# A change to a kernel

A Trainium2 kernel in raw Bass. Each change is traced through the code before it is run; then its result is given, and at the end why.

## The inputs

From the reference program:

~~~python
D_MODEL = 2048
BATCH = 1
SEQ = 256
DEPTH = 1
BRANCH_W = D_MODEL // 2
N_BRANCHES = 3
CONV_A_WIDTH = 31
ATT_PATTERNS = ((128, 1), (512, 4), (2048, 16))
ATT_GROUPS = len(ATT_PATTERNS)
ATT_HEADS = 8
ATT_HEAD_DIM = BRANCH_W // ATT_HEADS
ATT_W = ATT_GROUPS * ATT_HEADS * ATT_HEAD_DIM
ATT_BLOCK = 128
CONV_C_WIDTH = 3
OFF_Q = 2 * BRANCH_W
OFF_K = OFF_Q + ATT_W
OFF_V = OFF_K + ATT_W
OFF_C = OFF_V + ATT_W
OFF_G = OFF_C + 3 * BRANCH_W
N_IN = OFF_G + N_BRANCHES * D_MODEL
MOE_EXPERTS = 64
MOE_TOPK = 8
MOE_GROUPS = 8
MOE_TOPK_GROUPS = 4
MOE_FFN = D_MODEL // 8
MOE_SHARED_FFN = MOE_FFN
MOE_ROUTED_SCALE = 2.5
MOE_BLOCK = 128
LN_EPS = 1e-5
NEG_INF = -1e30
kernel_name = "hybrid_gated_conformer_dilated_shortconv_moe"
_drawn_inputs = setup_inputs
def setup_inputs(seed: int = 0) -> dict:
    key = jax.random.key(seed)
    ks = jax.random.split(key, 21)
    L, D, F = DEPTH, D_MODEL, MOE_FFN
    beta = (8.0 * DEPTH) ** -0.25
    def nrm(k, shape, scale):
        return jax.random.normal(k, shape, jnp.float32) * scale
    return {
        "x": nrm(ks[0], (BATCH, SEQ, D), 1.0),
        "w_in": nrm(ks[1], (L, D, N_IN), D ** -0.5),
        "conv_a_w": nrm(ks[2], (L, CONV_A_WIDTH, BRANCH_W), CONV_A_WIDTH ** -0.5),
        "conv_a_b": nrm(ks[3], (L, BRANCH_W), 0.01),
        "ln_a_g": 1.0 + nrm(ks[4], (L, BRANCH_W), 0.01),
        "ln_a_b": nrm(ks[5], (L, BRANCH_W), 0.01),
        "conv_c_w": nrm(ks[6], (L, CONV_C_WIDTH, BRANCH_W), CONV_C_WIDTH ** -0.5),
        "w_branch": nrm(ks[7], (L, N_BRANCHES, BRANCH_W, D), BRANCH_W ** -0.5),
        "w_out": nrm(ks[8], (L, D, D), D ** -0.5 * beta),
        "ln1_g": 1.0 + nrm(ks[9], (L, D), 0.01),
        "ln1_b": nrm(ks[10], (L, D), 0.01),
        "router_w": nrm(ks[11], (L, D, MOE_EXPERTS), D ** -0.5),
        "router_bias": nrm(ks[12], (L, MOE_EXPERTS), 0.01),
        "w_gate": nrm(ks[13], (L, MOE_EXPERTS, D, F), D ** -0.5),
        "w_up": nrm(ks[14], (L, MOE_EXPERTS, D, F), D ** -0.5),
        "w_down": nrm(ks[15], (L, MOE_EXPERTS, F, D), F ** -0.5 * beta),
        "ws_gate": nrm(ks[16], (L, D, MOE_SHARED_FFN), D ** -0.5),
        "ws_up": nrm(ks[17], (L, D, MOE_SHARED_FFN), D ** -0.5),
        "ws_down": nrm(ks[18], (L, MOE_SHARED_FFN, D), MOE_SHARED_FFN ** -0.5 * beta),
        "ln2_g": 1.0 + nrm(ks[19], (L, D), 0.01),
        "ln2_b": nrm(ks[20], (L, D), 0.01),
    }
def setup_inputs(seed=0):
    import zlib
    import numpy as np
    out = dict(_drawn_inputs(seed))
    spreads = {}
    factors = {'conv_a_b': 3.419, 'ln_a_g': 4.488, 'ln_a_b': 10.77, 'ln2_g': 33.893, 'ln2_b': 33.377}
    for name, (base, spread) in spreads.items():
        noise = np.random.default_rng([zlib.crc32(name.encode()), seed]).standard_normal(out[name].shape)
        drawn = base * np.exp(spread * noise) if base else spread * noise
        out[name] = __import__('jax').numpy.asarray(drawn.astype(out[name].dtype))
    for name, factor in factors.items():
        out[name] = (out[name] * factor).astype(out[name].dtype)
    return out
~~~

## The kernel

This version passes the check below. Parts that the changes do not touch are left out, as marked.

~~~python
from contextlib import ExitStack
import concourse.bass as bass
from concourse import mybir
P = 128
F32 = mybir.dt.float32
F32R = mybir.dt.float32r
I32 = mybir.dt.int32
U32 = mybir.dt.uint32
ACT = mybir.ActivationFunctionType
ALU = mybir.AluOpType
AX_X = mybir.AxisListType.X
KB = 1024
# ... lines 13 to 26 left out
class Unit:
    def __init__(self, base, length, i, j):
        self.n = base + length * i + j
        self.ring = j % 4
        self.bank = j % 2
        self.half = j % 2
        self.raw = (j // 2) % 2
        self.raw_count = base // 4 + (length // 4) * i + j // 4 + 1
        self.bank_count = base // 2 + (length // 2) * i + j // 2
        self.first = isinstance(i, int) and base + length * i + j < 4
        self.first_bank = isinstance(i, int) and base + length * i + j < 2
def build(nc, x, w_in, conv_a_w, conv_a_b, ln_a_g, ln_a_b, conv_c_w, w_branch, w_out, ln1_g, ln1_b,
          router_w, router_bias, w_gate, w_up, w_down, ws_gate, ws_up, ws_down, ln2_g, ln2_b, out):
    DEPTH, D, N_IN = w_in.shape
    assert DEPTH == 1
    TOK = x.shape[1]
    TT = TOK // P
    KT = D // P
    C = conv_a_w.shape[2]
    CT = C // P
    TAPS_A = conv_a_w.shape[1]
    TAPS_C = conv_c_w.shape[1]
# ... lines 49 to 62 left out
    N_PAR = TAPS_A + 3 + TAPS_C
# ... lines 64 to 66 left out
    with ctx:
        base0 = -(-nc.sbuf_base // 32) * 32
        def at(name, shape, dt, kb):
            return nc.alloc_sbuf_tensor_at(name, shape, dt, offset=base0 + int(kb * KB))
        def sem(name):
            return ctx.enter_context(nc.semaphore(name))
        raw = [at(f"raw{r}", [P, 4096], F32, 16 * r) for r in range(2)]
        w_both = at("w_both", [P, 2, 4, 2048], F32R, 32)
        w_hi, w_lo = w_both[:, 0, :, :], w_both[:, 1, :, :]
        x_both = at("x_both", [P, 2, KT, TOK], F32R, 96)
        x_hi, x_lo = x_both[:, 0, :, :], x_both[:, 1, :, :]
        x_rows = at("x_rows", [P, TT, D], F32, 128)
        par_rows = at("par_rows", [N_PAR, C], F32, 144)
# ... lines 80 to 114 left out
        tok_no = tiny[:, 22:24]
        chunk_sum = tiny[:, 24:32].rearrange("p (a c) -> p a c", a=2)
        squares = tiny[:, 32:34]
# ... lines 118 to 123 stand in the diff
        ln_g = at("ln_g", [P, D], F32, 128)
        ln_b = at("ln_b", [P, D], F32, 136)
        ring = [at(f"ring{r}", [P, 2, 2048], F32, 16 * r) for r in range(RING)]
# ... lines 127 to 171 left out
        before = at("before", [P, P], F32, 205.75)
        ps_proj = [nc.alloc_psum_tensor(f"ps_proj{r}", [P, 512], F32) for r in range(2)]
        ps_s = [nc.alloc_psum_tensor(f"ps_s{r}", [P, 1024], F32) for r in range(2)]
        ps_t = nc.alloc_psum_tensor("ps_t", [P, 1024], F32)
        turn_ring = [ps_s[0][:, 0:512], ps_s[0][:, 512:1024]]
        x_ring = turn_ring + [ps_t[:, 0:512], ps_t[:, 512:1024]]
        turned_p = [ps_s[0][:, 512:1024], ps_t[:, 0:768]]
        attended = [ps_t[:, 768:768 + P], ps_t[:, 768 + P:768 + 2 * P]]
        y_bank = [ps_s[c // 2][:, c % 2 * 512:(c % 2 + 1) * 512] for c in range(4)]
# ... lines 181 to 187 stand in the diff
        x2 = x[0]
        out2 = out[0]
# ... lines 190 to 196 left out
        sh_up_v = ws_up.rearrange("e (p t) f -> e p (t f)", p=P)
        sh_down_v = ws_down.rearrange("e (t p) c -> e p t c", p=P)
        s_x = [sem(f"s_x{tt}") for tt in range(TT)]
# ... lines 200 to 205 stand in the diff
            "s_scored", "s_masked", "s_exp", "s_norm", "s_pturn", "s_pt", "s_av", "s_att"))
        s_asig, s_glu, s_conv, s_asum, s_acent, s_asq, s_avar, s_astd, s_anorm, s_aout = map(sem, (
            "s_asig", "s_glu", "s_conv", "s_asum", "s_acent", "s_asq", "s_avar", "s_astd", "s_anorm", "s_aout"))
        s_main, s_wmain, s_summed, s_gsig, s_chsum, s_cbsum, s_wsum, s_osum = map(sem, (
            "s_main", "s_wmain", "s_summed", "s_gsig", "s_chsum", "s_cbsum", "s_wsum", "s_osum"))
        s_ctap, s_gated, s_added, s_brhi, s_brlo, s_mhi, s_mlo = map(sem, (
            "s_ctap", "s_gated", "s_added", "s_brhi", "s_brlo", "s_mhi", "s_mlo"))
        s_xr, s_lnp, s_var, s_std, s_scaled = map(sem, (
            "s_xr", "s_lnp", "s_var", "s_std", "s_scaled"))
        s_hturn, s_tokact, s_tokdve, s_hhi, s_hlo, s_rw, s_logit, s_score, s_chosen, s_count, s_counted, s_tab, s_bias = map(
            sem, ("s_hturn", "s_tokact", "s_tokdve", "s_hhi", "s_hlo", "s_rw", "s_logit", "s_score", "s_chosen", "s_count",
                  "s_counted", "s_tab", "s_bias"))
        s_tokturn, s_shgu, s_shsig, s_shhid, s_shturn, s_shht, s_shd, s_shacc = map(sem, (
            "s_tokturn", "s_shgu", "s_shsig", "s_shhid", "s_shturn", "s_shht", "s_shd", "s_shacc"))
        s_w = [sem(f"s_w{r}") for r in range(RING)]
        s_jobw = [sem(f"s_jobw{r}") for r in range(RING)]
        s_unit, s_select, s_gathered, s_xt, s_wmm, s_slotw, s_sig, s_hidden, s_hturned, s_ht = map(sem, (
            "s_unit", "s_select", "s_gathered", "s_xt", "s_wmm", "s_slotw", "s_sig", "s_hidden", "s_hturned", "s_ht"))
        s_spread, s_spreadt, s_yhi, s_ylo, s_comb, s_acc = map(sem, (
            "s_spread", "s_spreadt", "s_yhi", "s_ylo", "s_comb", "s_acc"))
        s_ln2p, s_done, s_turned_par, s_par_t, s_jobs, s_jobsel = map(sem, (
            "s_ln2p", "s_done", "s_turned_par", "s_par_t", "s_jobs", "s_jobsel"))
        s_stats, s_eps, s_rowchunk, s_yhic, s_yloc, s_mean, s_square, s_root, s_again, s_jobdone = map(sem, (
            "s_stats", "s_eps", "s_rowchunk", "s_yhic", "s_yloc", "s_mean", "s_square", "s_root", "s_again", "s_jobdone"))
        s_out = [sem(f"s_out{tt}") for tt in range(TT)]
        s_shifted = [sem(f"s_shifted{tt}") for tt in range(TT)]
        s_pool, s_dve = map(sem, ("s_pool", "s_dve"))
        def seg(name, n, length, base):
            return {"name": name, "n": n, "len": length, "base": base, "unroll": name in ("aval", "cc")}
        segs, units = [], 0
# ... lines 236 to 242 left out
        def chunk(name, i, c):
            if name in ("qk0", "v0", "qk1", "v1"):
                first = {"qk": 0, "v0": 6, "v1": 6}[name if name in ("v0", "v1") else "qk"]
                col = OFF_Q + first * C + i * C + int(name[-1]) * (C // 2) + c * 256
            elif name == "aval":
                col = i * 512 + c * 256
            elif name == "agate":
                col = C + i * 512 + c * 256
            elif name in ("cb", "cc", "ch"):
                col = OFF_C + ("cb", "cc", "ch").index(name) * C + i * 512 + c * 256
            elif name == "gb" and c < 4:
                col = OFF_G + i * (D // 2) + c * 256
            elif name == "gb":
                return w_branch_v[:, bass.ds((i // 2) * CT, CT), bass.ds((i % 2) * (D // 2) + (c - 4) * 512, 512)]
            else:
                return w_out_v[:, :, bass.ds(i * 512 + c * 256, 256)]
            return w_in_v[:, :, bass.ds(col, 256)]
        def wide(name, j):
            return name == "gb" and j >= 8
        def raw_half(u, w):
            if w:
                return raw[u.raw][:, :].rearrange("p (t c) -> p t c", t=CT)[:, :, u.half * 256:u.half * 256 + 256]
# ... lines 265 to 273 stand in the diff
        MAINS_BEFORE = {"qk0": 0, "v0": 24, "aval": 36, "qk1": 44, "v1": 68, "cc": 80}
        def mains(name, i, j):
            return MAINS_BEFORE[name] + 4 * i + j + 1
        def wide_out(u):
            return [ps_s[1], ps_t][u.bank][:, :].rearrange("p (h a c) -> p h a c", h=2, a=2)
        def stream(eng, per_unit, evacuate, after):
            prev = None
            for s in segs:
                def body(i, s=s, prev=prev):
                    for j in range(s["len"]):
                        u = Unit(s["base"], s["len"], i, j)
# ... lines 285 to 293 stand in the diff
                            evacuate(s["name"], i - 1, jj, Unit(s["base"], s["len"], i - 1, jj))
                        elif prev is not None:
                            jj = prev["len"] + j - 3
                            evacuate(prev["name"], prev["n"] - 1, jj, Unit(prev["base"], prev["len"], prev["n"] - 1, jj))
# ... lines 298 to 310 left out
        LAST_OUT = KT // 4 - 1
# ... lines 312 to 330 left out
        def evacuated(eng, name):
            for r in range(2):
                eng.wait_ge(s_ev[r], at_seg[name]["base"] // 2)
# ... lines 334 to 349 left out
        block = ctx.enter_context(nc.Block())
        @block.sync
# ... lines 352 to 361 stand in the diff
                            dst = raw[u.raw][:, :].rearrange("p (t c) -> p t c", t=CT)
                        else:
# ... lines 364 to 369 stand in the diff
                sp.wait_ge(s_lo, units - 2 + 2 * n)
                sp.dma_start(ring[n][:, :, :].rearrange("p a m -> p (a m)"),
                             v[0:1, :, :].rearrange("e p m -> (e p) m")).then_inc(s_w[n], 16)
            sp.wait_ge(s_mm, units)
            sp.dma_start(ring[2][:, :, :], sh_down_v[0]).then_inc(s_w[2], 16)
# ... lines 375 to 378 left out
            def load_quad(q):
                for k in range(2):
                    p = 2 * q + k
                    for j in range(6):
                        n = N_SHARED + 6 * p + j
                        if not (isinstance(n, int) and n < RING):
                            sp.wait_ge(s_unit, n - RING + 1)
# ... lines 386 to 389 left out
            def load_job(i):
                e = [sp.value_load(job_expert[0:1, bass.ds(2 * i + a, 1)], min_val=0, max_val=E - 1) for a in range(2)]
                for j in range(6):
                    sp.wait_ge(s_unit, N_SHARED + 6 * (PAIRS + i) + j - RING + 1)
# ... lines 394 to 400 left out
            for tt in range(TT):
                for half in range(2):
                    cols = slice(half * (D // 2), (half + 1) * (D // 2))
                    sp.wait_ge(s_out[tt], half + 1)
# ... lines 405 to 407 left out
        def _(pool):
# ... lines 409 to 424 left out
            for j in range(CT):
                pool.wait_ge(s_asig, j + 1)
                row = a_pad[:, j, TAPS_A - 1:]
                pool.tensor_tensor(row, row, a_sig[j % 2][:, :], ALU.mult).then_inc(s_glu, 1)
            pool.wait_ge(s_conv, CT * TAPS_A)
            pool.memset(c_pad[:, :, 0:TAPS_C - 1], 0.0).then_inc(s_const, 1)
# ... lines 431 to 433 left out
            def add_branch(i, k):
                w = 4 * i + k
                pool.wait_ge(s_gated, w + 1)
                if not (isinstance(w, int) and w == 0):
                    pool.wait_ge(s_added, w)
                m = merged[:, bass.ds((i % 2) * CT + 2 * k, 2), :]
                pool.tensor_tensor(m, m, gated[k % 2][:, :, :], ALU.add).then_inc(s_added, 1)
# ... lines 441 to 445 left out
            pool.wait_ge(s_mm, BASE_OUT)
            pool.dma_start(acc[:, :, :], x2.rearrange("(a p) c -> p a c", p=P)).then_inc(s_xr, 16)
            pool.wait_ge(s_mlo, 4)
# ... lines 449 to 455 left out
            pool.affine_select(out=before[:, :], in_=before[:, :], compare_op=ALU.is_ge, fill=0.0, base=-1,
                               pattern=[[1, P]], channel_multiplier=-1).then_inc(s_tab, 1)
            pool.wait_ge(s_comb, 8 * QUADS)
            pool.dma_start(ln2_gt[:, :], ln2_g.to_broadcast([P, D])).then_inc(s_ln2p, 16)
# ... lines 460 to 481 stand in the diff
                    both = q_k[:, bass.ds(i, 1), j, :]
                    act.wait_ge(s_mm, u.n + 1)
                    nc.scalar.activation(both.rearrange("p a c -> p (a c)"), main, ACT.Copy).then_inc(s_main, 1)
                elif name in ("v0", "v1"):
# ... lines 486 to 492 stand in the diff
                    if j == 0 and isinstance(i, int):
                        act.wait_ge(s_const, 4)
                    act.wait_ge(s_mm, u.n + 1)
                    nc.scalar.activation(dst, main, ACT.Copy).then_inc(s_main, 1)
                elif name == "agate":
                    act.wait_ge(s_summed, 4 * i + j + 1)
                    nc.scalar.activation(a_sig[j % 2][:, :], a_sig[j % 2][:, :], ACT.Sigmoid).then_inc(s_asig, 1)
                elif name == "cc":
                    if j == 0 and isinstance(i, int):
                        act.wait_ge(s_const, 6)
                    dst = c_pad[:, bass.ds(4 * i + j, 1), TAPS_C - 1:].rearrange("p a c -> p (a c)")
                    act.wait_ge(s_mm, u.n + 1)
                    nc.scalar.activation(dst, main, ACT.Copy).then_inc(s_main, 1)
                elif name == "gb" and j < 8:
                    act.wait_ge(s_summed, CT * (i + 1) + j + 1)
                    nc.scalar.activation(gates[:, j, :], gates[:, j, :], ACT.Sigmoid).then_inc(s_gsig, 1)
                elif name == "gb":
                    w = 4 * i + j - 8
                    if not (isinstance(w, int) and w < 2):
                        act.wait_ge(s_added, w - 1)
                    act.wait_ge(s_mm, u.n + 1)
                    nc.scalar.activation(gated[j % 2][:, :, :], wide_out(u)[:, :, 0, :], ACT.Copy).then_inc(s_wmain, 1)
# ... lines 515 to 521 left out
            def take_probs(half, head):
                for r in range(2):
# ... lines 524 to 527 left out
                    nc.scalar.activation(p_t[r][:, :, :],
                                         turned_p[r][:, 0:3 * (r + 1) * P].rearrange("p (a b) -> p a b", b=P),
                                         ACT.Copy).then_inc(s_pt, 1)
            def take_values(half, head):
                act.wait_ge(s_av, HALF * half + head + 1)
                for r in range(2):
                    nc.scalar.activation(branch[:, 1, HALF * half + head, r * P:(r + 1) * P], attended[r],
                                         ACT.Copy).then_inc(s_att, 1)
            def attend(half, w):
                if 7 <= w < 7 + HALF:
                    take_values(half, w - 7)
                if 6 <= w < 6 + HALF:
                    take_probs(half, w - 6)
                if 5 <= w < 5 + HALF:
# ... lines 542 to 560 stand in the diff
                if name == "gb" and j == 6:
                    if first:
                        act.wait_ge(s_aout, CT)
                        evacuated(act, "gb")
# ... lines 565 to 573 stand in the diff
            act.dma_start(rw[:, :, :], router_w[0].rearrange("(p t) e -> p t e", p=P)).then_inc(s_rw, 16)
            def root(tt):
                act.wait_ge(s_var, tt + 1)
                nc.scalar.activation(std[:, tt:tt + 1], var_eps[:, tt:tt + 1], ACT.Sqrt).then_inc(s_std, 1)
            def turn_rows(tt):
                act.wait_ge(s_shifted[tt], 1)
                nc.scalar.activation(h_turn[:, tt, :].rearrange("p (t q) -> p t q", t=KT),
                                     acc[:, tt, :].rearrange("p (q t) -> p t q", t=KT), ACT.Copy).then_inc(s_hturn, 1)
            def take_tokens(n):
                act.wait_ge(s_tokturn, n + 1)
                tt, t = n // 4, n % 4 * 4
                nc.scalar.activation(xt[:, t:t + 4, tt * P:(tt + 1) * P],
                                     tok_bank[n].rearrange("p (t c) -> p t c", t=4), ACT.Copy).then_inc(s_tokact, 1)
            def round_rows(tt):
                act.wait_ge(s_hturn, tt + 1)
                nc.scalar.activation(h_hi[:, tt, :], h_turn[:, tt, :], ACT.Copy).then_inc(s_hhi, 1)
# ... lines 590 to 657 left out
            def one_job(i):
                for t in range(4):
                    act.wait_ge(s_gathered, job_tokens(i) + t + 1)
                    nc.scalar.activation(xt[:, 4 * t:4 * t + 4, 0:2 * SLOTS], swing[t % 2].rearrange("p (a c) -> p a c", a=4),
                                         ACT.Copy).then_inc(s_xt, 1)
# ... lines 663 to 666 left out
                for half in range(2):
                    nc.scalar.activation(y_hi[0][:, half * 1024:(half + 1) * 1024], y_half[half][:, :],
                                         ACT.Copy).then_inc(s_yhi, 1)
# ... lines 670 to 679 left out
        def _(dve):
# ... lines 681 to 689 left out
            for n in range(8):
                dve.wait_ge(s_xhi, n + 1)
                tt, t = n // 4, n % 4 * 4
                nc.vector.tensor_tensor(x_lo[:, t:t + 4, tt * P:(tt + 1) * P],
                                        x_ring[n % 4].rearrange("p (t c) -> p t c", t=4),
# ... lines 695 to 703 stand in the diff
                dve.wait_ge(s_mm, u.n - j + last_order.index(j) + 1 if last else u.n + 1)
                ps = ps_proj[u.bank]
                rest = ps[:, TOK:2 * TOK]
                both_sums = ps[:, :].rearrange("p (a c) -> p c a", a=2)
                if name in ("qk0", "qk1"):
                    both = q_k[:, bass.ds(i, 1), j, :].rearrange("p a c -> p (a c)")
                    dve.wait_ge(s_main, mains(name, i, j))
                    nc.vector.tensor_tensor(both, rest, both, ALU.add).then_inc(s_ev[u.bank], 1)
                elif name in ("v0", "v1"):
# ... lines 713 to 719 stand in the diff
                    dve.wait_ge(s_main, mains(name, i, j))
                    nc.vector.tensor_tensor(dst, rest, dst, ALU.add).then_inc(s_ev[u.bank], 1)
                elif name == "agate":
                    n = 4 * i + j
                    if not (isinstance(n, int) and n < 2):
# ... lines 725 to 727 left out
                    dve.sem_inc(s_ev[u.bank], 1)
                elif name == "cc":
                    dst = c_pad[:, bass.ds(4 * i + j, 1), TAPS_C - 1:].rearrange("p a c -> p (a c)")
                    dve.wait_ge(s_main, mains(name, i, j))
                    nc.vector.tensor_tensor(dst, rest, dst, ALU.add).then_inc(s_ev[u.bank], 1)
                elif name == "ch":
# ... lines 734 to 738 left out
                    nc.vector.tensor_reduce(y, both_sums, AX_X, ALU.add).then_inc(s_ev[u.bank], 1)
                    dve.wait_ge(s_ev[u.bank], u.bank_count + 1)
                    dst = c_pad[:, bass.ds(n, 1), TAPS_C - 1:].rearrange("p a c -> p (a c)")
                    nc.vector.tensor_tensor(dst, y, dst, ALU.mult).then_inc(s_chsum, 1)
                    dve.wait_ge(s_chsum, n + 1)
                    for k in range(TAPS_C):
# ... lines 745 to 751 left out
                        dve.wait_ge(s_ctap, n * TAPS_C + k + 1)
                elif name == "cb":
# ... lines 754 to 759 left out
                    nc.vector.tensor_reduce(a_sig[j % 2][:, :], both_sums, AX_X, ALU.add).then_inc(s_ev[u.bank], 1)
                    dve.wait_ge(s_ev[u.bank], u.bank_count + 1)
                    nc.vector.tensor_tensor(y, a_sig[j % 2][:, :], y, ALU.mult).then_inc(s_cbsum, 1)
                elif name == "out":
# ... lines 764 to 770 stand in the diff
                    nc.vector.tensor_tensor(cols, sums[:, 2 * P:4 * P], cols, ALU.add).then_inc(s_ev[u.bank], 1)
                    if last and j >= 2:
                        dve.wait_ge(s_ev[0], units // 2)
                        if j == 3:
                            dve.wait_ge(s_ev[1], units // 2)
                        nc.vector.bn_stats(stats[:, j % 2, i, :], acc[:, j % 2, 512 * i:512 * i + 512]).then_inc(s_stats, 1)
                    elif not last and j == 3:
                        for r in range(2):
                            dve.wait_ge(s_ev[r], u.bank_count + 1)
# ... lines 780 to 782 left out
                elif not wide(name, j):
                    if j == 0 and not (isinstance(i, int) and i == 0):
                        dve.wait_ge(s_gated, 4 * i)
                    elif j == 0:
                        dve.wait_ge(s_aout, CT)
# ... lines 788 to 790 left out
                    dve.sem_inc(s_ev[u.bank], 1)
                else:
# ... lines 793 to 798 left out
                    dve.sem_inc(s_ev[u.bank], 1)
                    if k == 0:
                        dve.wait_ge(s_gsig, CT * (i + 1))
# ... lines 802 to 838 left out
            def after(name, i, j):
                first = isinstance(i, int) and i == 0
# ... lines 841 to 856 left out
                if first and j == 3 and name == "ch":
                    dve.wait_ge(s_asum, 1)
                    nc.vector.tensor_scalar(a_mean[:, :], ps_s[0][:, 0:TOK], 1.0 / C, None, ALU.mult).then_inc(s_dve, 1)
                    dve.wait_ge(s_dve, dve_done(1))
                    nc.vector.tensor_tensor(branch[:, 0, :, :], branch[:, 0, :, :],
                                            a_mean[:, :].unsqueeze(1).to_broadcast([P, CT, TOK]),
                                            ALU.subtract).then_inc(s_acent, 1)
                if first and j == 3 and name == "cb":
# ... lines 865 to 870 stand in the diff
                    nc.vector.tensor_tensor(branch[:, 0, :, :], branch[:, 0, :, :],
                                            a_mean[:, :].unsqueeze(1).to_broadcast([P, CT, TOK]),
                                            ALU.mult).then_inc(s_anorm, 1)
                if name == "gb" and j == 6:
                    dve.wait_ge(s_brhi, i + 1)
# ... lines 876 to 883 stand in the diff
                                                ALU.subtract).then_inc(s_mlo, 1)
            def step(ins, k=1):
# ... lines 886 to 908 left out
            def leave_rows(tt):
                dve.wait_ge(s_hhi, tt + 1)
                nc.vector.tensor_tensor(h_lo[:, tt, :], h_turn[:, tt, :], h_hi[:, tt, :].bitcast(F32),
                                        ALU.subtract).then_inc(s_hlo, 1)
# ... lines 913 to 1015 left out
            def select_job(i):
                dve.wait_ge(s_spread, QUADS + i)
                for a in range(2):
                    e = dve.value_load(job_expert[0:1, bass.ds(2 * i + a, 1)], min_val=0, max_val=E - 1)
                    first = dve.value_load(job_first[0:1, bass.ds(2 * i + a, 1)], min_val=0, max_val=TOK)
# ... lines 1021 to 1124 left out
        def _(pe):
            pe.wait_ge(s_const, 2)
            for n in range(8):
# ... lines 1128 to 1131 left out
                    pe.wait_ge(s_xlo, n - 3)
                for k in range(4):
                    ins = pe.transpose(x_ring[n % 4][:, k * P:(k + 1) * P], x_rows[:, tt, (t + k) * P:(t + k + 1) * P],
# ... lines 1135 to 1147 stand in the diff
                hi, lo = tiles(w_hi, u, w), tiles(w_lo, u, w)
                if w:
                    if j == 8:
                        pe.wait_ge(s_brlo, i + 1)
                    for half in range(2):
                        sums = wide_out(u)[:, half, :, :]
                        cols = slice(half * P, (half + 1) * P)
                        for t in range(CT):
                            pe.matmul(sums, hi[:, t, cols], branch_both[:, :, t, :], start=(t == 0), stop=False)
                            ins = pe.matmul(sums[:, 0, :], lo[:, t, cols], branch_hi[:, t, :], start=False,
                                            stop=(t == CT - 1))
                elif by_pair(name):
# ... lines 1160 to 1173 stand in the diff
                    sums = ps_proj[u.bank]
                    for t in range(KT):
                        pe.matmul(sums[:, :], hi[:, t, :], x_both[:, :, t, :], start=(t == 0), stop=False)
                        ins = pe.matmul(sums[:, 0:TOK], lo[:, t, :], x_hi[:, t, :], start=False, stop=(t == KT - 1))
                ins.then_inc(s_mm, 1)
# ... lines 1179 to 1205 left out
                ins.then_inc(s_av, 1)
            def channel_sum(src, col):
                for c in range(CT):
# ... lines 1209 to 1222 stand in the diff
                    if 3 <= w < 3 + HALF:
                        if w == 3:
                            evacuated(pe, name)
# ... lines 1226 to 1228 left out
                if name == "ch" and w == 0:
                    pe.wait_ge(s_conv, CT * TAPS_A)
# ... lines 1231 to 1237 left out
            for s in segs:
                name = s["name"]
                for i in range(s["n"] if s["unroll"] else 1):
                    for j in range(s["len"]):
                        before_unit(name, 4 * i + j)
                        multiply(name, i, j, Unit(s["base"], s["len"], i, j))
                        after_unit(name, 4 * i + j)
                if not s["unroll"]:
                    with pe.Fori(1, s["n"] - (name == "out")) as i:
                        for j in range(s["len"]):
# ... lines 1248 to 1256 stand in the diff
                for t in range(KT):
                    tok = slice(tt * P, (tt + 1) * P)
                    pe.matmul(sums, merged_hi[:, t, tok], both[:, :, :, t, :], start=(t == 0), stop=False)
                    ins = pe.matmul(sums[:, 0:2 * P], merged_lo[:, t, tok], hi[:, :, t, :], start=False, stop=(t == KT - 1))
                ins.then_inc(s_mm, 1)
            def turn_tokens(tt):
                pe.wait_ge(s_shifted[tt], 1)
                rows = acc[:, tt, :].rearrange("p (q t) -> p t q", t=KT)
                for n in range(4 * tt, 4 * tt + 4):
                    t = n % 4 * 4
                    for k in range(4):
                        ins = pe.transpose(tok_bank[n][:, k * P:(k + 1) * P], rows[:, t + k, :], ident[:, :])
# ... lines 1269 to 1274 stand in the diff
            def shared_in(n, tt):
                w = ring[n][:, :, :].rearrange("p a m -> p (a m)")
                for t in range(KT):
                    ins = pe.matmul(ps_proj[tt][:, n * F:(n + 1) * F], xt[:, t, tt * P:(tt + 1) * P],
                                    w[:, t * F:(t + 1) * F], start=(t == 0), stop=(t == KT - 1))
                return ins
# ... lines 1281 to 1287 stand in the diff
            for r in range(2):
# ... lines 1289 to 1296 stand in the diff
            pe.wait_ge(s_tab, 2)
            count = lambda k: swing[1][:, k * E:(k + 1) * E]
# ... lines 1299 to 1306 left out
            def gather_part(q, first, n=4):
                for t in range(first, first + n):
                    if t >= 2 and t != 5:
                        pe.wait_ge(s_xt, 8 * q + (t - 1 if t < 4 else t - (1 if t < 6 else 1)))
# ... lines 1311 to 1316 left out
            def slot_weights(q):
                pe.wait_ge(s_xt, 8 * q + 7)
# ... lines 1319 to 1327 left out
            pe.wait_ge(s_xt, 3)
# ... lines 1329 to 1333 left out
            pe.wait_ge(s_xt, 4)
            gather_part(0, 4, 1)
            pe.wait_ge(s_shht, 1)
# ... lines 1337 to 1346 stand in the diff
                ins.then_inc(s_shd if tt else s_unit, 1)
            def gate_up(p, j, k, landed, count):
                pe.wait_ge(landed, count)
                w = ring[unit_slot(j)]
                for t in range(KT // 2):
# ... lines 1352 to 1365 left out
            def down(p, j, landed, count, by_chunk=False, more=False):
                pe.wait_ge(landed, count)
# ... lines 1368 to 1539 left out
~~~

## The check

Each version is built for the chip and then run in the instruction-level simulator with its race detector on. The run must end, and the outputs must be finite and agree with the reference within bounds. A version can fail by a data race, a semaphore race, a deadlock, NaN or inf, wrong values, a read of memory that it has not written, or a refusal by the build. The simulator fills memory that was never written with NaN and refuses most reads of bytes that still belong to an earlier tile.

## Change 1, to the kernel above

~~~diff
--- before.py
+++ after.py
@@ -118,6 +118,7 @@
         minus_mean = tiny[:, 34:36]
         row_total = tiny[:, 36:38]
         eps = tiny[:, 38:39]
+        w_last = at("w_last", [P, 2, 2, 2048], F32R, 160)
         merged_hi = at("merged_hi", [P, KT, TOK], F32R, 96)
         merged_lo = at("merged_lo", [P, KT, TOK], F32R, 112)
         acc = at("acc", [P, TT, D], F32, 144)
@@ -181,7 +182,7 @@
         y_half = [ps_s[0], ps_s[1]]
         swing = [ps_t[:, 0:512], ps_t[:, 512:1024]]
         shared_bank = [ps_proj[0][:, :], ps_proj[1][:, :], swing[0], swing[1]]
-        tok_bank = y_bank[2:] + swing + y_bank
+        tok_bank = swing[:1] + y_bank[2:] + swing[1:] + y_bank
         last_bank = swing + [ps_proj[0][:, :], ps_proj[1][:, :]]
         def gather_swing(t):
             return t % 2 if t < 4 else (t + 1) % 2
@@ -200,6 +201,7 @@
         s_par, s_const, s_residue, s_turned, s_xhi, s_xlo = map(sem, (
             "s_par", "s_const", "s_residue", "s_turned", "s_xhi", "s_xlo"))
         s_raw = [sem(f"s_raw{r}") for r in range(2)]
+        s_raw_first, s_hi_first, s_lo_first = map(sem, ("s_raw_first", "s_hi_first", "s_lo_first"))
         s_hi, s_lo, s_mm = map(sem, ("s_hi", "s_lo", "s_mm"))
         s_ev = [sem(f"s_ev{r}") for r in range(2)]
         s_scored, s_masked, s_exp, s_norm, s_pturn, s_pt, s_av, s_att = map(sem, (
@@ -265,9 +267,26 @@
             return raw[u.raw][:, :].rearrange("p (t c) -> p t c", t=KT)[:, :, u.half * P:u.half * P + P]
         def tiles(ring, u, w):
             return ring[:, u.ring, :].rearrange("p (t c) -> p t c", t=CT if w else KT)
+        def is_first_unit(u):
+            return isinstance(u.n, int) and u.n == 0
+        def in_first_pair(u):
+            return isinstance(u.n, int) and u.n < 2
+        def in_last_pair(u):
+            return isinstance(u.n, int) and u.n >= units - 2
+        def split_hi(u, w):
+            if in_last_pair(u):
+                return w_last[:, 0, u.half, :].rearrange("p (t c) -> p t c", t=KT)
+            return tiles(w_hi, u, w)
+        def split_lo(u, w):
+            if in_last_pair(u):
+                return w_last[:, 1, u.half, :].rearrange("p (t c) -> p t c", t=KT)
+            return tiles(w_lo, u, w)
+        K_HALVES = (slice(0, KT // 2), slice(KT // 2, KT))
         def by_pair(name):
             return name in ("v0", "v1", "out")
-        def pair_out(j):
+        def pair_out(name, j):
+            if name in ("v0", "v1"):
+                return ps_s[j // 2][:, 512 * (j % 2):512 * (j % 2) + 512]
             if j // 2 == 0:
                 return ps_s[0][:, 512 * (j % 2):512 * (j % 2) + 512]
             return ps_proj[j % 2][:, :]
@@ -285,9 +304,10 @@
                         per_unit(s["name"], i, j, u)
                         if j >= 3:
                             if s["name"] == "out" and isinstance(i, int) and i == LAST_OUT:
-                                evacuate(s["name"], i - 1, 3, Unit(s["base"], s["len"], i - 1, 3))
+                                for jj in (2, 3):
+                                    evacuate(s["name"], i - 1, jj, Unit(s["base"], s["len"], i - 1, jj))
                             evacuate(s["name"], i, j - 3, Unit(s["base"], s["len"], i, j - 3))
-                        elif s["name"] == "out" and isinstance(i, int) and i == LAST_OUT and j == 2:
+                        elif s["name"] == "out" and isinstance(i, int) and i == LAST_OUT and j >= 1:
                             pass
                         elif not (isinstance(i, int) and i == 0):
                             jj = s["len"] + j - 3
@@ -352,10 +372,22 @@
         def _(sp):
             for tt in range(TT):
                 sp.dma_start(x_rows[:, tt, :], x2[tt * P:(tt + 1) * P, :]).then_inc(s_x[tt], 16)
+            def load_parameters():
+                row = 0
+                for v, k in ((conv_a_w[0, 0:16], 16), (conv_a_w[0, 16:TAPS_A], TAPS_A - 16), (conv_a_b, 1), (ln_a_g, 1),
+                             (ln_a_b, 1), (conv_c_w[0], TAPS_C)):
+                    sp.dma_start(par_rows[row:row + k, :], v).then_inc(s_par, 16)
+                    row += k
             for s in segs:
                 def body(i, s=s):
                     for c in range(s["len"] // 2):
                         u = Unit(s["base"], s["len"], i, 2 * c)
+                        if is_first_unit(u):
+                            whole = raw[u.raw][:, :].rearrange("p (t c) -> p t c", t=KT)
+                            for h, landed in enumerate((s_raw_first, s_raw[u.raw])):
+                                part = slice(h * (KT // 2), (h + 1) * (KT // 2))
+                                sp.dma_start(whole[:, part, :], chunk(s["name"], i, c)[:, part, :]).then_inc(landed, 16)
+                            continue
                         if not u.first:
                             sp.wait_ge(s_lo, u.n - 2)
                         if s["name"] == "gb" and c >= 4:
@@ -364,6 +396,8 @@
                             dst = raw[u.raw][:, :].rearrange("p (t c) -> p t c", t=KT)
                         sp.dma_start(dst, chunk(s["name"], i, c)).then_inc(s_raw[u.raw], 16)
                 body(0)
+                if s["name"] == "qk0":
+                    load_parameters()
                 with sp.Fori(1, s["n"]) as i:
                     body(i)
             for n, v in enumerate((sh_gate_v, sh_up_v)):
@@ -460,22 +494,27 @@
             pool.dma_start(ln2_bt[:, :], ln2_b.to_broadcast([P, D])).then_inc(s_ln2p, 16)
         @block.scalar
         def _(act):
-            row = 0
-            for v, k in ((conv_a_w[0], TAPS_A), (conv_a_b, 1), (ln_a_g, 1), (ln_a_b, 1), (conv_c_w[0], TAPS_C)):
-                act.dma_start(par_rows[row:row + k, :], v).then_inc(s_par, 16)
-                row += k
             for n in range(8):
                 act.wait_ge(s_turned, n + 1)
                 tt, t = n // 4, n % 4 * 4
                 nc.scalar.activation(x_hi[:, t:t + 4, tt * P:(tt + 1) * P],
                                      x_ring[n % 4].rearrange("p (t c) -> p t c", t=4), ACT.Copy).then_inc(s_xhi, 1)
             def split(name, i, j, u):
+                if is_first_unit(u):
+                    act.wait_ge(s_raw_first, 16)
+                    for v in (u, Unit(0, 4, 0, 1)):
+                        nc.scalar.activation(tiles(w_hi, v, False)[:, K_HALVES[0], :], raw_half(v, False)[:, K_HALVES[0], :],
+                                             ACT.Copy).then_inc(s_hi_first, 1)
                 if u.half == 0:
                     act.wait_ge(s_raw[u.raw], 16 * u.raw_count)
-                if not u.first:
+                if in_first_pair(u):
+                    nc.scalar.activation(tiles(w_hi, u, False)[:, K_HALVES[1], :], raw_half(u, False)[:, K_HALVES[1], :],
+                                         ACT.Copy).then_inc(s_hi, 1)
+                    return
+                if not u.first and not in_last_pair(u):
                     act.wait_ge(s_mm, u.n - 3)
                 w = wide(name, j)
-                nc.scalar.activation(tiles(w_hi, u, w), raw_half(u, w), ACT.Copy).then_inc(s_hi, 1)
+                nc.scalar.activation(split_hi(u, w), raw_half(u, w), ACT.Copy).then_inc(s_hi, 1)
             def evacuate(name, i, j, u):
                 main = ps_proj[u.bank][:, 0:TOK]
                 if name in ("qk0", "qk1"):
@@ -486,7 +525,7 @@
                     m = j // 2 * 2
                     dst = v_rows[:, bass.ds(i, 1), m:m + 2, j % 2, :].rearrange("p a h c -> p (a h) c")
                     act.wait_ge(s_mm, u.n + 1)
-                    nc.scalar.activation(dst, pair_out(j)[:, 0:2 * P].rearrange("p (h c) -> p h c", h=2),
+                    nc.scalar.activation(dst, pair_out(name, j)[:, 0:2 * P].rearrange("p (h c) -> p h c", h=2),
                                          ACT.Copy).then_inc(s_main, 1)
                 elif name == "aval":
                     dst = a_pad[:, bass.ds(4 * i + j, 1), TAPS_A - 1:].rearrange("p a c -> p (a c)")
@@ -542,19 +581,19 @@
                     exps(half, w - 5)
             def after(name, i, j):
                 first = isinstance(i, int) and i == 0
-                last = j == 3
                 if name in ("aval", "cc"):
                     attend(int(name == "cc"), 4 * i + j)
                 if name in ("agate", "ch") and first:
                     attend(int(name == "ch"), 8 + j)
-                if first and last and name == "ch":
+                if not first and j == 0 and name == "ch":
                     act.wait_ge(s_acent, 1)
                     nc.scalar.activation(a_sq[:, :, :], branch[:, 0, :, :], ACT.Square).then_inc(s_asq, 1)
-                if first and last and name == "cb":
+                if not first and j == 0 and name == "cb":
                     act.wait_ge(s_avar, 1)
                     nc.scalar.activation(a_rstd[:, :], a_mean[:, :], ACT.Sqrt).then_inc(s_astd, 1)
+                if not first and j >= 2 and name == "cb":
                     act.wait_ge(s_anorm, 1)
-                    for c in range(CT):
+                    for c in range(4 * (j - 2), 4 * (j - 1)):
                         nc.scalar.activation(branch[:, 0, c, :], branch[:, 0, c, :], ACT.Silu,
                                              scale=par[:, c, TAPS_A + 1:TAPS_A + 2],
                                              bias=par[:, c, TAPS_A + 2:TAPS_A + 3]).then_inc(s_aout, 1)
@@ -565,9 +604,9 @@
                     nc.scalar.activation(branch_hi[:, :, :],
                                          branch[:, bass.ds(i // 2, 1), :, :].rearrange("p n t c -> p (n t) c"),
                                          ACT.Copy).then_inc(s_brhi, 1)
-                if name == "out" and first and j in (0, 2):
-                    act.wait_ge(s_added, 20 if j == 0 else 24)
-                    for c in range(j, j + 2):
+                if name == "out" and first and j < 3:
+                    act.wait_ge(s_added, 20 + 2 * j)
+                    for c in ((0, 1), (2,), (3,))[j]:
                         nc.scalar.activation(merged_hi[:, 4 * c:4 * c + 4, :], merged[:, 4 * c:4 * c + 4, :],
                                              ACT.Copy).then_inc(s_mhi, 1)
             stream(act, split, evacuate, after)
@@ -695,9 +734,21 @@
                                         x_hi[:, t:t + 4, tt * P:(tt + 1) * P].bitcast(F32),
                                         ALU.subtract).then_inc(s_xlo, 1)
             def split(name, i, j, u):
+                if is_first_unit(u):
+                    for k, v in enumerate((u, Unit(0, 4, 0, 1))):
+                        dve.wait_ge(s_hi_first, k + 1)
+                        nc.vector.tensor_tensor(tiles(w_lo, v, False)[:, K_HALVES[0], :],
+                                                raw_half(v, False)[:, K_HALVES[0], :],
+                                                tiles(w_hi, v, False)[:, K_HALVES[0], :].bitcast(F32),
+                                                ALU.subtract).then_inc(s_lo_first, 1)
                 dve.wait_ge(s_hi, u.n + 1)
+                if in_first_pair(u):
+                    nc.vector.tensor_tensor(tiles(w_lo, u, False)[:, K_HALVES[1], :], raw_half(u, False)[:, K_HALVES[1], :],
+                                            tiles(w_hi, u, False)[:, K_HALVES[1], :].bitcast(F32),
+                                            ALU.subtract).then_inc(s_lo, 1)
+                    return
                 w = wide(name, j)
-                nc.vector.tensor_tensor(tiles(w_lo, u, w), raw_half(u, w), tiles(w_hi, u, w).bitcast(F32),
+                nc.vector.tensor_tensor(split_lo(u, w), raw_half(u, w), split_hi(u, w).bitcast(F32),
                                         ALU.subtract).then_inc(s_lo, 1)
             def evacuate(name, i, j, u):
                 last = name == "out" and isinstance(i, int) and i == LAST_OUT
@@ -713,7 +764,7 @@
                     m = j // 2 * 2
                     dst = v_rows[:, bass.ds(i, 1), m:m + 2, j % 2, :].rearrange("p a h c -> p (a h) c")
                     dve.wait_ge(s_main, mains(name, i, j))
-                    nc.vector.tensor_tensor(dst, pair_out(j)[:, 2 * P:4 * P].rearrange("p (h c) -> p h c", h=2), dst,
+                    nc.vector.tensor_tensor(dst, pair_out(name, j)[:, 2 * P:4 * P].rearrange("p (h c) -> p h c", h=2), dst,
                                             ALU.add).then_inc(s_ev[u.bank], 1)
                 elif name == "aval":
                     dst = a_pad[:, bass.ds(4 * i + j, 1), TAPS_A - 1:].rearrange("p a c -> p (a c)")
@@ -764,7 +815,7 @@
                     if isinstance(i, int) and i == 0 and j == 0:
                         dve.wait_ge(s_xr, 16)
                     cols = acc[:, j % 2, bass.ds(512 * i + 2 * P * (j // 2), 2 * P)]
-                    sums = pair_out(j)
+                    sums = pair_out(name, j)
                     nc.vector.scalar_tensor_tensor(out=cols, in0=cols, scalar=ALPHA, in1=sums[:, 0:2 * P],
                                                    op0=ALU.mult, op1=ALU.add).then_inc(s_osum, 1)
                     dve.wait_ge(s_osum, 4 * i + (last_order.index(j) if last else j) + 1)
@@ -865,6 +916,7 @@
                     dve.wait_ge(s_asum, 2)
                     nc.vector.tensor_scalar(a_mean[:, :], ps_s[0][:, 512:512 + TOK], 1.0 / C, LN_EPS, ALU.mult,
                                             ALU.add).then_inc(s_avar, 1)
+                if not first and j == 0 and name == "cb":
                     dve.wait_ge(s_astd, 1)
                     nc.vector.reciprocal(a_mean[:, :], a_rstd[:, :]).then_inc(s_dve, 1)
                     dve.wait_ge(s_dve, dve_done(1))
@@ -876,8 +928,8 @@
                     nc.vector.tensor_tensor(branch_lo[:, :, :],
                                             branch[:, bass.ds(i // 2, 1), :, :].rearrange("p n t c -> p (n t) c"),
                                             branch_hi[:, :, :].bitcast(F32), ALU.subtract).then_inc(s_brlo, 1)
-                if name == "out" and first and j in (0, 2):
-                    for c in range(j, j + 2):
+                if name == "out" and first and j < 3:
+                    for c in ((0, 1), (2,), (3,))[j]:
                         dve.wait_ge(s_mhi, c + 1)
                         nc.vector.tensor_tensor(merged_lo[:, 4 * c:4 * c + 4, :], merged[:, 4 * c:4 * c + 4, :],
                                                 merged_hi[:, 4 * c:4 * c + 4, :].bitcast(F32),
@@ -1135,13 +1187,33 @@
                                        ident[:, :])
                 ins.then_inc(s_turned, 1)
             pe.wait_ge(s_xlo, 8)
+            def first_pair(u):
+                if is_first_unit(u):
+                    for k, v in enumerate((u, Unit(0, 4, 0, 1))):
+                        pe.wait_ge(s_lo_first, k + 1)
+                        for t in range(KT // 2):
+                            pe.matmul(ps_proj[v.bank][:, :], tiles(w_hi, v, False)[:, t, :], x_both[:, :, t, :],
+                                      start=(t == 0), stop=False)
+                            pe.matmul(ps_proj[v.bank][:, 0:TOK], tiles(w_lo, v, False)[:, t, :], x_hi[:, t, :],
+                                      start=False, stop=False)
+                pe.wait_ge(s_lo, u.n + 1)
+                for t in range(KT // 2, KT):
+                    pe.matmul(ps_proj[u.bank][:, :], tiles(w_hi, u, False)[:, t, :], x_both[:, :, t, :], start=False, stop=False)
+                    ins = pe.matmul(ps_proj[u.bank][:, 0:TOK], tiles(w_lo, u, False)[:, t, :], x_hi[:, t, :],
+                                    start=False, stop=(t == KT - 1))
+                ins.then_inc(s_mm, 1)
             def multiply(name, i, j, u):
                 if by_pair(name) and j % 2 == 0:
+                    return
+                if in_first_pair(u):
+                    first_pair(u)
                     return
                 pe.wait_ge(s_lo, u.n + 1)
                 if by_pair(name):
                     for r in range(2):
                         pe.wait_ge(s_ev[r], u.bank_count - 1)
+                elif name in ("aval", "cc") and i == 0 and j < 2:
+                    pe.wait_ge(s_ev[u.bank], u.bank_count - 1)
                 elif not u.first_bank:
                     pe.wait_ge(s_ev[u.bank], u.bank_count)
                 w = wide(name, j)
@@ -1160,14 +1232,19 @@
                     hi = w_hi[:, u.ring - 1:u.ring + 1, :].rearrange("p r (t c) -> p r t c", t=KT)
                     both = w_both[:, :, u.ring - 1:u.ring + 1, :].rearrange("p a r (t c) -> p a r t c", t=KT)
                     m_hi, m_lo = (merged_hi, merged_lo) if name == "out" else (x_hi, x_lo)
+                    parts = ((0, KT, None),)
                     if name == "out" and j == 1 and isinstance(i, int):
-                        pe.wait_ge(s_mlo, 4)
-                    for tt in range(TT):
-                        sums = pair_out(j - 1 + tt)
-                        for t in range(KT):
-                            pe.matmul(sums, m_hi[:, t, tt * P:(tt + 1) * P], both[:, :, :, t, :], start=(t == 0), stop=False)
-                            ins = pe.matmul(sums[:, 0:2 * P], m_lo[:, t, tt * P:(tt + 1) * P], hi[:, :, t, :], start=False,
-                                            stop=(t == KT - 1))
+                        parts = ((0, 8, 2), (8, 12, 3), (12, 16, 4))
+                    for begin, end, ready in parts:
+                        if ready is not None:
+                            pe.wait_ge(s_mlo, ready)
+                        for tt in range(TT):
+                            sums = pair_out(name, j - 1 + tt)
+                            for t in range(begin, end):
+                                pe.matmul(sums, m_hi[:, t, tt * P:(tt + 1) * P], both[:, :, :, t, :], start=(t == 0),
+                                          stop=False)
+                                ins = pe.matmul(sums[:, 0:2 * P], m_lo[:, t, tt * P:(tt + 1) * P], hi[:, :, t, :],
+                                                start=False, stop=(t == KT - 1))
                     ins.then_inc(s_mm, 2)
                     return
                 else:
@@ -1209,14 +1286,14 @@
                     ins = pe.matmul(ps_s[0][:, col:col + TOK], ones[:, :], src[:, c, :], start=(c == 0), stop=(c == CT - 1))
                 ins.then_inc(s_asum, 1)
             def turn_parameters():
-                pe.wait_ge(s_par, 16 * 5)
+                pe.wait_ge(s_par, 16 * 6)
                 for r in range(2):
                     for c in range(4):
                         ins = pe.transpose(ps_s[1][:, r * 512 + c * N_PAR:r * 512 + (c + 1) * N_PAR],
                                            par_rows[:, (4 * r + c) * P:(4 * r + c + 1) * P], ident[0:N_PAR, 0:N_PAR])
                     ins.then_inc(s_turned_par, 1)
             def before_unit(name, w):
-                if name == "qk0" and w == 3:
+                if name == "qk0" and w == 2:
                     turn_parameters()
                 if name in ("aval", "cc"):
                     half = int(name == "cc")
@@ -1248,9 +1325,10 @@
                             multiply(name, i, j, Unit(s["base"], s["len"], i, j))
             def last_columns(j):
                 r, tt = j // 2 * 2, j % 2
-                hi = w_hi[:, r:r + 2, :].rearrange("p r (t c) -> p r t c", t=KT)
-                both = w_both[:, :, r:r + 2, :].rearrange("p a r (t c) -> p a r t c", t=KT)
-                sums = pair_out(j)
+                pair = w_last[:, :, :, :] if r else w_both[:, :, 0:2, :]
+                both = pair.rearrange("p a r (t c) -> p a r t c", t=KT)
+                hi = both[:, 0, :, :, :]
+                sums = pair_out("out", j)
                 pe.wait_ge(s_lo, units - 2 + r)
                 for b in range(2):
                     pe.wait_ge(s_ev[b], units // 2 - 3 + j // 2)
@@ -1269,6 +1347,10 @@
                     ins.then_inc(s_tokturn, 1)
             def logits(tt):
                 for t in range(KT):
+                    if t % 4 == 0 and tt == 0:
+                        pe.wait_ge(s_tokact, t // 4 + 1)
+                    elif t % 4 == 0:
+                        pe.wait_ge((s_tokact, s_tokdve)[t // 4 % 2], (5, 1, 6, 2)[t // 4])
                     ins = pe.matmul(swing[0][:, tt * E:(tt + 1) * E], xt[:, t, tt * P:(tt + 1) * P], rw[:, t, :],
                                     start=(t == 0), stop=(t == KT - 1))
                 return ins
@@ -1281,7 +1363,6 @@
             for j in last_order:
                 last_columns(j)
             turn_tokens(0)
-            pe.wait_ge(s_tokact, 4)
             pe.wait_ge(s_rw, 16)
             logits(0)
             pe.wait_ge(s_w[0], 16)
@@ -1289,8 +1370,6 @@
                 pe.wait_ge(s_ev[r], units // 2)
             shared_in(0, 0)
             turn_tokens(1)
-            pe.wait_ge(s_tokact, 6)
-            pe.wait_ge(s_tokdve, 2)
             logits(1).then_inc(s_logit, 1)
             shared_in(0, 1).then_inc(s_unit, 1)
             pe.wait_ge(s_chosen, 1)
@@ -1337,10 +1416,12 @@
             gather_part(0, 5, 3)
             slot_weights(0)
             pe.wait_ge(s_w[2], 16)
-            pe.wait_ge(s_slotw, 4)
-            pe.wait_ge(s_xt, 8)
             for tt in (1, 0):
                 for c in range(4):
+                    if tt and c == 2:
+                        pe.wait_ge(s_xt, 8)
+                    elif tt and c == 3:
+                        pe.wait_ge(s_slotw, 4)
                     for f in range(FT):
                         ins = pe.matmul(shared_bank[c] if tt else y_bank[c], sh_ht[:, f, tt * P:(tt + 1) * P],
                                         ring[2][:, f, c * 512:(c + 1) * 512], start=(f == 0), stop=(f == FT - 1))
~~~

### Trace

1. Hunks in order.
- `w_last`: new SBUF tensor, [P,2,2,2048] F32R, 32 KiB per partition at 160 to 192 KB.
- `tok_bank`: order becomes swing[0], y_bank[2], y_bank[3], swing[1], then y_bank.
- Semaphores `s_raw_first`, `s_hi_first`, `s_lo_first`.
- Helpers `split_hi`/`split_lo` (last pair goes to `w_last`); `pair_out(name, j)`: v0/v1 now use ps_s[0] and ps_s[1], out keeps ps_s[0] and ps_proj.
- `stream`: the last out trip defers evacuation of unit 2 of the previous trip from j=2 to j=3.
- sync: parameters are loaded here in six DMAs; unit 0 and 1 raw load is cut in two.
- scalar and vector: first pair split in K halves; LN-A work moved to later trips; out rounding of `merged` in three pieces.
- tensor: `first_pair`, `ps_proj` waits for aval/cc, three-part out pair, 6 parameter DMAs, turned at w==2, `last_columns` on `w_last`, finer waits in `logits` and the shared down.

2. First pair. Does the halved load keep `s_raw[0]` counts? Unit 0: `u.raw=0`; h=0 increments `s_raw_first` by 16, h=1 increments `s_raw[0]` by 16. Scalar waits `s_raw_first` 16, then `s_raw[0]` 16*raw_count = 16 (base 0, 0+0+1). One DMA per semaphore wait, so no mixed increments. `continue` skips `s_lo`, which unit 0 skipped anyway as `u.first`. Unit 2 goes to raw[1]; unit 4 waits `s_lo` >= 2 and overwrites raw[0]. `s_lo` reaches 2 after DVE's second-half subtractions of both units; the first halves precede them on the in-order DVE queue, which is strict FIFO. Scalar's raw reads precede through `s_hi`. Closed.

3. Scalar order: unit 0 emits first halves of units 0 and 1, then the second half of unit 0 with `s_hi`=1; unit 1 gives `s_hi`=2. DVE waits `s_hi_first` k+1 and `s_hi` u.n+1. `Unit(0,4,0,1)` has ring 1, bank 1, half 1: the right slots. Closed.

4. PE `first_pair`. Unit 0: first half of ps_proj[0] with start at t=0, then of ps_proj[1]; then the second half of unit 0. Unit 1: its second half. Two groups are open at once, but ps_proj[0] and [1] are [P,512] F32, one bank each. The start clears one bank, as the Trainium skill's PSUM page states, so neither clears the other. `x_hi` columns 0 to TOK accumulate in both groups. Unit 0's evacuation waits `s_mm` 1. Unit 0 and 1 touch banks at first use: `u.first_bank`. The `s_lo` waits are 1 and 2. The w_hi second halves reach PE through DVE, which waited on scalar. Closed.

5. Ring reuse: unit 4 split waits `s_mm` >= 1 for u.n=4 (u.n-3). Unit 0's `s_mm`=1 follows all its matmuls. Unit 5 waits 2. w_lo for unit 4 follows `s_hi` 5. Closed.

6. Parameters. par_rows at 144 KB, rows 16+15+1+1+1+3 = 37 = N_PAR with TAPS_A=31, TAPS_C=3: 31+3+3=37. Six increments of 16, wait 16*6: full total, so every DMA has landed. `load_parameters` is issued after body(0) of qk0, which loads c=0,1 only (raw[0], raw[1]), both without waits beyond `u.first`. Does it delay anything into a cycle? Sync issues units 0..3, parameters, then unit 4. PE turns at w==2, before unit 2, waits for DMAs issued without dependency. No cycle. conv_a_w[0,0:16] is a 2-D AP of 16 rows. The target ps_s[1] at w==2 versus 3: ps_s[0] serves x_ring at the start, ps_s[1] is not among x_ring (`turn_ring` is ps_s[0], plus ps_t). Identity use is as before. No prior writer of ps_s[1]. `s_turned_par` consumers wait on it; their place in the streams follows `after`, left out. They wait on a PE event that now comes earlier. Closed.

7. v0/v1 in ps_s. Unit j: pair 0 goes to ps_s[0] both banks, pair 1 (j=2,3) to ps_s[1]. Formerly pair 1 went to ps_proj. First v0 pair writes ps_s[0]: x_ring reads there finished by `s_xlo` 8. v0 pair 1 writes ps_s[1]: parameters' transposes are read by someone on `s_turned_par`; qk0 has 24 units, v0 begins at 24. By-pair waits `s_ev[r] >= bank_count-1`. For j=3 of v0 trip 0: n=27, bank_count=13, wait 12 on each: units up to 23 plus... 12 counts per bank are units 0 to 23. So for j=1: n=25, bank_count=12, wait 11: units 0 to 21. Unit 24's pair at ps_s[0] needs no ps_proj. Pair 1 at trip 0 needs ps_s[1] free of parameters. The reader is in an unseen `after`; if it is on an engine whose stream precedes the evacuation of units to 23, DVE's or ACT's, `s_ev` 12 covers it only on that queue's order: `s_ev[bank]` is incremented by DVE after `s_main` by ACT, so either engine's earlier program work precedes. Closed as far as printed.

8. Pair reuse: trip 1 j=1: n=29, bank_count=14, wait 13 on each: units up to 25 evacuated, which are j=0,1 of trip 0 in ps_s[0]. Correct. j=3: n=31, bank_count 15, wait 14: units to 27, ps_s[1]. Correct.

9. After v0 comes aval (unit 36, MAINS gives v0 12 units: trips 3). aval j=0: n=36, wait changed to bank_count-1 = 17 in place of 18; ps_proj[0]'s last user is a qk0 unit (22), as v0 left ps_proj. 17 counts cover bank-0 units up to 32. Safe. j=1: same. aval j=2: bank_count 19 covers unit 36. Safe. For cc: MAINS 80 after v1 68 to 79; between them base in units may include other segments, but the immediately preceding by-pair segment must be v1. Is it? MAINS ordering places agate without main counts; agate, qk1, v1, then cc. If the order of segs is aval, agate, qk1, v1, cc, this is right. The seg list is left out; MAINS needs v1 (68+12=80) just before cc, and ch/cb follow per attend(ch, 8+j). Consistent.

10. But attention of half 0 runs during aval, on ps_s[0] and ps_s[1] for scores, with ps_t. `before_unit` for aval: scores written at w=0. Does PE wait for v0's last evacuation before ps_s[1] is overwritten? Printed: `if w == 3: evacuated(pe, name)` for the values matmul; scores at w=0 write some bank of `ps_s`. Before change, v0 pair 0 already used ps_s[0] and pair 1 used ps_proj; now pair 1 of trip 2 (units 34,35) sits in ps_s[1] until evacuated. Wait available: at aval j=0 `before_unit` precedes `multiply`, so scores at w=0 come before any aval `s_ev` wait. Units 34, 35 are evacuated three units later, in the aval trip's j=1,2 (jj = len+j-3). Where do scores go? `turned_p` is ps_s[0][512:1024] and ps_t[0:768]; `attended` is ps_t[768:1024]. Scores need another area: with r rows, 128 tokens by up to 3 groups by keys; softmax over r=0: 384 and r=1: 768 columns. That leaves ps_s[0][0:512] and ps_s[1] (768 columns, two banks). `turned_p[0]` has 384 in ps_s[0] second bank. The exact score lines are left out, but in `before_unit` the printed line after `half = int(name == "cc")` is `if 3 <= w < 3 + HALF:` and at w==3 `evacuated(pe, name)` waits `s_ev[r] >= base//2`, which covers units 34 and 35. Work starts at w=3, consistent with `exps(half, w - 5)`. Closed for both halves. Earlier attention reads of ps_s precede v1 by a whole qk1 segment.

11. LN-A moves. ch and cb have two trips of four units, so "not first and j==0" occurs once, inside a one-trip Fori. `s_acent` comes from DVE at ch trip 0 j=3; ACT squares at trip 1 j=0. DVE writes `a_mean` with `s_avar` at cb trip 0 j=3; ACT's Sqrt and DVE's reciprocal are at trip 1 j=0. ACT gets there needing the raw load and `s_mm` of cb unit 0, so no cycle. `s_asq` still precedes cb. Silu in j=2,3 handles channels 0–3 and 4–7: 8 increments of `s_aout`, awaited as `CT` in gb. Closed.

12. Out rounding. `add_branch` has w = 4i+k, 24 adds; trip 5 writes tiles 8+2k. Chunks 0,1 need 20; chunk 2 (tiles 8–11) needs w=21, 22 adds; chunk 3 needs 24. `20 + 2 * j` gives these. Gated w=21, 22, 23 are evacuated at out j=0,1,2, before each `after`. PE parts wait `s_mlo` 2, 3, 4; tt sums lie in the two banks of ps_s[0], start only at t=0, stop only at t=15. Closed.

13. Last trip. Evacuations run (2,1) at j=0, nothing at j=1,2, then (2,2),(2,3),(3,0) at j=3: order kept. The last-pair splits need no `s_mm`, since `w_last` is fresh. `last_columns` waits `s_lo` units-2 or units, and `s_ev` units//2-3 or -2, i.e. trip 2's pair 0 or 1 evacuated; DVE reaches these before waiting on the last columns. No cycle. sync's ring loads remain behind `s_lo`, raw being shared as before.

14. Does `w_last` at 160–192 KB overlay live data? `acc` ends at 160. ACT has seen `s_mm` >= units-6, hence gb reads, `s_mlo` 4 and all adds are done. Occupants of 160–192 (and `rw`, loaded after the ACT stream with no wait) are in left-out lines, so an overlay with a constant or `rw` cannot be excluded or shown.

15. tok_bank. n=0 is swing[0]; `logits(0)` starts there after `s_tokact` 1. n=1,2 sit in y_bank[2],[3], rewritten by n=6,7 after `logits(0)` waited for 4. `logits(1)` waits (5, tokdve 1, 6, tokdve 2), fitting alternate ACT/DVE copies of n=4..7 and the former totals of 6 and 2; the DVE assignment is left out. ACT reads other banks while PE writes swing[0]. Closed as far as printed.

16. Shared down, tt=1: c=0,1 in ps_proj, whose gate/up sums were consumed before `s_shht`; c=2 in swing[0] after `s_xt` 8 (t=7, gather_swing 0); c=3 in swing[1] after `s_slotw` 4, the slot weights having waited `s_xt` 7 (t=6, swing[1]). tt=0 follows both. Closed.

17. No printed line produces a failure. The riskiest access is the write of `w_last` without a ring wait; the `s_mm` wait of the preceding unit orders it after the earlier phases' reads, with the layout of 160–192 KB the remaining doubt. The next riskiest, v0's second pair in ps_s[1], closes on `evacuated(pe, name)`. The forecast is a pass.

Verdict before the run: it passes the check (chance of passing: 77 in 100).

### Result

The version passed the check. It also gave the right result on a Trainium2 chip.

## Why change 1 passed

A near version failed with a data race:

~~~text
PsumBankConflict: PSUM bank conflict (core 0): Activation READ(ps_t) and the earlier PE WRITE(ps_t) both use PSUM bank 6, partitions 0-31, and nothing orders them: the earlier instruction is PE instruction #6665 and engine Activation is only synchronized with PE instructions through #6660.
Prior Instruction I-9081 :  PE Matmult wait:S[s_tokact]>=1 out=[dt.float32@ps_t_set:[[1024, 128], [1, 64]]] in=[dt.float32@rw_104_set:[[1024, 128], [1, 64]], dt.float32@xt_106_set:[[4096, 128], [1, 128]]] start_tensor_calc=True stop_tensor_calc=False tile_size=(128, 128) tile_position=(0, 0) 
[cut]
~~~

From that version to this one:

~~~diff
--- before.py
+++ after.py
@@ -183,5 +183,5 @@
         swing = [ps_t[:, 0:512], ps_t[:, 512:1024]]
         shared_bank = [ps_proj[0][:, :], ps_proj[1][:, :], swing[0], swing[1]]
-        tok_bank = y_bank[2:] + swing + y_bank
+        tok_bank = swing[:1] + y_bank[2:] + swing[1:] + y_bank
         last_bank = swing + [ps_proj[0][:, :], ps_proj[1][:, :]]
         def gather_swing(t):
~~~

The easiest break was the early start of router logits. `logits(0)` now waits only `s_tokact` 1 before its first matmul overwrites `swing[0]`, while ACT still has three token copies of that half to make.

`tok_bank = swing[:1] + y_bank[2:] + swing[1:] + y_bank` puts n=0 in `swing[0]`, n=1 and 2 in `y_bank[2]` and `y_bank[3]`, n=3 in `swing[1]`. The copy that `s_tokact` 1 reports is thus the only one reading `swing[0]`; the other three read other banks.

The near version had `y_bank[2:] + swing + y_bank`, so `swing[0]` held n=2, freed only at `s_tokact` 3. Its message names a Matmult with `wait:S[s_tokact]>=1` writing `ps_t` bank 6, against an Activation read. The read is likely the copy of n=2: four transposes of n=3 fit between #6660 and the matmul #6665.

The rule comes from the message, and the Trainium skill's PSUM page agrees: a TensorE write and a ScalarE read of one bank and quadrant must be ordered. The near version on the chip: not run.

The trace in hindsight. The forecast was right. Step 15 decided it: it places n=0 in `swing[0]` after `s_tokact` 1 and notes that ACT then reads other banks. Step 17 nevertheless ranked `w_last` and the v0 pair as riskier.

Two details of the trace are false. Step 1 says that unit 2 of the previous out trip was evacuated at j=2 before the change; `jj = s["len"] + j - 3` gives jj=2 at j=1, so the change defers it from j=1 to j=3, as step 13 has it. Step 10 first puts the scores at w=0 and the w == 3 wait with the values; the printed `if 3 <= w < 3 + HALF:` and `exps(half, w - 5)` point to scores from w=3, as the end of that step says. Neither bears on the forecast.

Steps 7, 9, 10 and 14 rest on left-out lines: the reader of the turned parameters, the segment order, the place of the scores, and the occupants of 160 to 192 KB. Step 10's score layout is a guess. Step 15 left the DVE token copies open, and step 16 the place of the slot weights. The pass settles these for this build in the simulator, and the chip run gave the right result.

To carry over. When one wait for a whole group of copies is split into a wait per copy, and one of these copies reads the PSUM bank the next matmul writes, check that it is the copy the first wait counts, and that the later copies read other banks.
